# A change to a kernel

A Trainium2 kernel in raw Bass. Each change is traced through the code before it is run; then its result is given, and at the end why.

## The inputs

From the reference program:

~~~python
D_MODEL = 1024
BATCH = 1
SEQ = 512
DEPTH = 1
HEAD_DIM = 64
DSA_HEADS = 8
DIFF_HEADS = 4
DIFF_DIM = 64
IDX_HEADS = 8
IDX_DIM = 64
TOPK_MAX = 256
D_FF = 4 * D_MODEL
ROPE_THETA = 10000.0
EPS = 1e-6
Q_BLOCK = 128
NEG = -1e30
DSA_W = DSA_HEADS * HEAD_DIM
DIFF_W = DIFF_HEADS * 2 * DIFF_DIM
MIX_W = DSA_W + DIFF_W
IN_SIZES = (DSA_W, DSA_W, DSA_W,
            IDX_HEADS * IDX_DIM, IDX_DIM, IDX_HEADS,
            DIFF_W, DIFF_W, DIFF_W)
IN_COLS = int(sum(IN_SIZES))
SPLIT_POINTS = tuple(int(v) for v in np.cumsum(IN_SIZES)[:-1])
f32 = jnp.float32
N_HEADS_ATTN = 8
N_KV_HEADS = 2
HEAD_DIM_ATTN = 64
ATTN_GROUP = N_HEADS_ATTN // N_KV_HEADS
WINDOW = 128
ATTN_BLOCK = WINDOW
N_REL_BUCKETS = 32
REL_MAX_DISTANCE = 128
N_HEADS_MLSTM = 4
HEAD_DIM_MLSTM = 128
MLSTM_CHUNK = 64
CONV_WIDTH = 5
ATTN_Q_W = N_HEADS_ATTN * HEAD_DIM_ATTN
ATTN_KV_W = N_KV_HEADS * HEAD_DIM_ATTN
MLSTM_W = N_HEADS_MLSTM * HEAD_DIM_MLSTM
MLSTM_GATE_W = 2 * 2 * N_HEADS_MLSTM
def setup_inputs(seed=0):
    out = dict(first_inputs(seed))
    for name, value in second_inputs(seed + 1).items():
        if name != "x":
            out[name + "_2"] = value
    return out
def setup_inputs(seed=0):
    import zlib
    import numpy as np
    out = dict(_drawn_inputs(seed))
    spreads = {}
    factors = {'g_post_mix': 2.721,
     'g_pre_mlp': 2.857,
     'g_post_mlp': 2.903,
     'lambda_q1': 8.0,
     'norm1_g_2': 8.0,
     'attn_q_gain_2': 8.0,
     'attn_k_gain_2': 8.0,
     'attn_sink_2': 8.0,
     'rel_bias_table_2': 2.926,
     'mlstm_conv_b_2': 64.0,
     'mlstm_out_gain_2': 8.0,
     'merge_b_2': 8.0,
     'norm2_g_2': 4.714,
     'b_router_group_2': 5.27,
     'b_router_expert_2': 7.163}
    for name, (base, spread) in spreads.items():
        noise = np.random.default_rng([zlib.crc32(name.encode()), seed]).standard_normal(out[name].shape)
        drawn = base * np.exp(spread * noise) if base else spread * noise
        out[name] = __import__('jax').numpy.asarray(drawn.astype(out[name].dtype))
    for name, factor in factors.items():
        out[name] = (out[name] * factor).astype(out[name].dtype)
    return out
~~~

## The kernel

This version passes the check below. Parts that the changes do not touch are left out, as marked.

~~~python
import math
from contextlib import ExitStack
import numpy as np
import concourse.bass as bass
from concourse import mybir
F32 = mybir.dt.float32
I32 = mybir.dt.int32
ALU = mybir.AluOpType
ACT = mybir.ActivationFunctionType
AX = mybir.AxisListType
P = 128
D = 1024
SEQ = 512
NT = SEQ // P
KT = D // P
# ... lines 16 to 24 left out
LAM_INIT = 0.8 - 0.6 * math.exp(-0.3 * 0)
CONV = 5
DM = 128
MROWS = 36
NE, NG, EPG = 32, 4, 8
BLK = 64
NBLK = -(-SEQ // BLK)
N_SMALL = 15
MAXJOBS = 2 * SEQ // BLK
TURN = 5
ROUND = 1.5 * 2.0 ** 23
FIXED = 4
DOUBLE_AT = (6, 12, 18, 24)
DOUBLES = len(DOUBLE_AT)
STATIC = NE + DOUBLES
BLOCKS = STATIC + MAXJOBS + 2
def block_order():
    plain = iter(range(FIXED + DOUBLES, NE))
    order = []
    for q in range(NE):
        if q in DOUBLE_AT:
            t = DOUBLE_AT.index(q)
            order += [(q, FIXED + t), (q, NE + t)]
        else:
            order.append((q, q if q < FIXED else next(plain)))
# ... lines 50 to 62 stand in the diff
    order = list(dict.fromkeys(uses))
    order.remove(FIXED_DOWN)
    return order[:N_PLACES] + [FIXED_DOWN] + order[N_PLACES:]
LOADS = by_first_use(piece_uses())
GIVEN_UP = list(dict.fromkeys(reversed(piece_uses())))[::-1]
SPLIT = LOADS[N_PLACES:N_PLACES + 2]
PLACE = {m: m for m in LOADS[:N_PLACES]}
COUNT = {m: 1 for m in LOADS[:N_PLACES]}
FOLLOWS = {}
for at, m in enumerate(LOADS[N_PLACES:]):
    FOLLOWS[m] = GIVEN_UP[at]
    PLACE[m] = PLACE[FOLLOWS[m]]
    COUNT[m] = COUNT[FOLLOWS[m]] + (2 if m in SPLIT else 1)
QA, KA, VA, QI, KI, WI, QD, KD, VD = 0, 512, 1024, 1536, 2048, 2112, 2120, 2632, 3144
QA2, KVA2, QM, KM, VM, OM, GM, MG = 0, 512, 768, 1280, 1792, 2304, 2816, 2832
def build(nc, io, out):
    ctx = ExitStack()
    with ctx:
        def sb(name, shape, dt=F32):
            return ctx.enter_context(nc.sbuf_tensor(name, shape, dt))
        def sem(name):
            return ctx.enter_context(nc.semaphore(name))
        ps = ctx.enter_context(nc.psum_tensor("ps", [P, 8, 512], F32))
        W = sb("W", [P, 8 * 4096 + 8 * 516])
        ring = [W[:, s * 4096:(s + 1) * 4096] for s in range(2)]
# ... lines 88 to 253 left out
        r_gm, r_low, r_v1, r_v2, r_dv, r_x2 = (work(NT) for _ in range(6))
        r_gd, r_ge, r_eq4, r_hg = (work(NT, NG) for _ in range(4))
        r_e, r_e2, r_eq8, r_h1, r_h2 = (work(NT, EPG) for _ in range(5))
# ... lines 257 to 259 left out
        r_two, r_jobs, r_near, r_far = (work(NE) for _ in range(4))
        r_one, r_ord, r_neg, r_move = (work(NE - FIXED) for _ in range(4))
# ... lines 262 to 305 left out
        gb_load = sem("gb_load")
# ... lines 307 to 320 left out
        lam_dot, lam_exp = sem("lam_dot"), sem("lam_exp")
        score_done, masked, negmax = sem("score_done"), sem("masked"), sem("negmax")
        exp_done, prob_ready = sem("exp_done"), sem("prob_ready")
        probT_done, pt_ready, pv_done = sem("probT_done"), sem("pt_ready"), sem("pv_done")
        o_sq, o_ss, o_std, o_evac = sem("o_sq"), sem("o_ss"), sem("o_std"), sem("o_evac")
        y_done, x_ready = sem("y_done"), sem("x_ready")
        ysumsq, ystd = sem("ysumsq"), sem("ystd")
        gates_raw, gate_abs, gate_rows = sem("gates_raw"), sem("gate_abs"), sem("gate_rows")
        conv_in, conv_done, qk_ready = sem("conv_in"), sem("conv_done"), sem("qk_ready")
        vone_done = sem("vone_done")
        vext_done, va2_done, sig_done = sem("vext_done"), sem("va2_done"), sem("sig_done")
        sq_done, ssb_done, hstd_done, qkn_done, kdup_done = (
            sem("sq_done"), sem("ssb_done"), sem("hstd_done"), sem("qkn_done"), sem("kdup_done"))
        btab_done, bline_ready, bline_store, bias_load = (
            sem("btab_done"), sem("bline_ready"), sem("bline_store"), sem("bias_load"))
        onehot_load = sem("onehot_load")
        grow_done, grow_evac, scan_done, gcol_done, acol_ready, em_ready = (
            sem("grow_done"), sem("grow_evac"), sem("scan_done"), sem("gcol_done"), sem("acol_ready"),
            sem("em_ready"))
        mb_done, nmd_done, wexp_done, qk_done, sw_done, num_done, hsum_done = (
            sem("mb_done"), sem("nmd_done"), sem("wexp_done"), sem("qk_done"), sem("sw_done"),
            sem("num_done"), sem("hsum_done"))
        mnorm_done = sem("mnorm_done")
        gate_sig, u_done = sem("gate_sig"), sem("u_done")
        gate_prod, gate_kept, gate_read = sem("gate_prod"), sem("gate_kept"), sem("gate_read")
        logits_done, r_exp, route_act = sem("logits_done"), sem("r_exp"), sem("route_act")
        h_store = [sem(f"h_store{s}") for s in range(2)]
        sel_ready, rank_done, slots_ready = sem("sel_ready"), sem("rank_done"), sem("slots_ready")
        wr_load, wr_scaled, masks_ready = sem("wr_load"), sem("wr_scaled"), sem("masks_ready")
        last_taken, first_ready, first_cols, first_w = sem("last_taken"), sem("first_ready"), sem("first_cols"), sem("first_w")
        root_ready, row_scaled = sem("root_ready"), sem("row_scaled")
        table_cols, table_rows = sem("table_cols"), sem("table_rows")
        fetches = sem("fetches")
        idT_done, ids_ready, job_ready = sem("idT_done"), sem("ids_ready"), sem("job_ready")
        piece_load = [sem(f"piece_load{p}") for p in range(N_PLACES)]
        first_half = sem("first_half")
        gather = [sem(f"gather{s}") for s in range(2)]
        rows_out, last_rows = sem("rows_out"), sem("last_rows")
        gu_half = [sem(f"gu_half{h}") for h in range(2)]
        down_half = [sem(f"down_half{h}") for h in range(2)]
        idcol_ready = sem("idcol_ready")
        EXPERT = ("xt", "xT", "gu", "silu", "hid", "ht", "hT", "down", "ys")
        ex = {n: sem(f"ex_{n}") for n in EXPERT}
        ov = {n: sem(f"over_{n}") for n in ("wa", "wb", "wd", "half_free")}
        out_store = sem("out_store")
        ASIDE = -1
        G1 = [("rope", 0, c, qiT[:, c, :]) for c in range(4)]
        G1 += [("ki", 1, 0, kiT), ("rope", ASIDE, 0, qdT[:, 0, :])]
        G1 += [("wi", ASIDE, 0, None)]
        N_IDX_FROM = len(G1)
        G1 += [("rope", ASIDE, c, qdT[:, c, :]) for c in range(1, 4)]
        G1 += [("rope", 2, c, kdT[:, c, :]) for c in range(4)]
        G1 += [("val", 3, i, vd[:, i, :]) for i in range(NT)]
        BESIDE1 = len(G1)
        for chunk, dst in ((4, qaT), (5, kaT)):
            G1 += [("rope", chunk, c, dst[:, c, :]) for c in range(4)]
        G1 += [("val", 6, i, va[:, i, :]) for i in range(NT)]
        def bank1(g):
            return 4 + g % 4 if g < BESIDE1 else 4 + g % 2
        def count1(g, kinds):
            return sum(G1[n][0] in kinds for n in range(g + 1))
        def piece(a):
            return (BESIDE1 + a // 2, a % 2) if a < 24 else None
        def group_over(a):
            return piece(a)[0] if a >= 0 and piece(a) and piece(a)[1] else None
        b = C_P2
        G2 = [("vm", b, i) for i in range(NT)]
        C_GATES = b + 1
        G2 += [("knorm", b + 1, 0), ("va2", b + 1, 0), ("va2", b + 1, 1)]
        G2 += [("qnorm", b + 2, c) for c in range(4)]
        BESIDE = len(G2)
        G2 += [("conv", b + 3, c) for c in range(4)] + [("conv", b + 4, c) for c in range(4)]
# ... lines 393 to 446 left out
        for half in range(2):
# ... lines 448 to 477 left out
                return up_kept, c + 2
            return up_read, 7 * (c - 1) + READ_BY[PRODUCTS[p - 1]]
        GATE_READ = dict(P2=1, P6=2, P3=4, P7=5, P4=7)
        def gate_bank(n):
            return 5 if n < 14 else 4 + (n - 14) % 4
        DOWN_BANK = dict(P1=0, P2=1, P5=2, P6=3, P3=4, P7=5, P4=6)
        T_PRE, T_MIX, T_MLP, T_N1, T_BR, T_N2 = range(6)
        NORM = {T_PRE: 0, T_MLP: 1, T_N1: 2, T_N2: 3}
        def turn_bank(n, i, half):
            if n in (T_MIX, T_MLP):
                return 2 + half
            if n == T_PRE:
                return (2 * i + half) % 7
            if n == T_BR:
                return i
            return (2 * i + half) % 4
        TURNS1 = [(T_MIX, 0), (T_MIX, 1), (T_MIX, 2), (T_MLP, 0), (T_MIX, 3), (T_MLP, 1), (T_MLP, 2), (T_MLP, 3)]
        def turned_by(n, i):
            if n in (T_MIX, T_MLP):
                return 8 + sum(len(turned_halves(a)) for a, _ in TURNS1[:TURNS1.index((n, i)) + 1])
            return {T_PRE: 0, T_N1: 20, T_BR: 28, T_N2: 32}[n] + len(turned_halves(n)) * (i + 1)
        def turned_halves(n):
            return (1,) if n in (T_MIX, T_BR) else (0, 1)
        def out_bank(i):
# ... lines 502 to 508 stand in the diff
        def given_up(m):
            q, j = divmod(FOLLOWS[m], 3)
            return ex["down" if j == 2 else "gu"], last_of(q) + 1
        assert STATIC % 2 == 0
        block = ctx.enter_context(nc.Block())
        @block.sync
        def _(sp):
            for i in range(NT):
                sp.dma_start(x[:, i, :], io["x"][0, i * P:(i + 1) * P, :]).then_inc(x_load[i], 16)
            def load(c, src):
                if c >= 2:
                    sp.wait_ge(*chunk_done[c - 2])
                k, n = src.shape[1], src.shape[2]
                dst = kv_view(c) if c == C_GATES else ring_view(c, k, n)
                sp.dma_start(dst, src).then_inc(ring_load[c % 2], 16)
            def up_cols(at):
                return io["w_up"][0][:, at].rearrange("(k p) c -> p k c", p=P)
            for c in range(2):
                load(c, chunks[c])
            def bcast(src):
                return src.partition_broadcast(P)
            smalls = []
            def small_in(dst, src):
                smalls.append(dst)
# ... lines 533 to 578 left out
            for half in range(2):
# ... lines 580 to 584 left out
                wa = ring[c % 2][:, 0:2048].rearrange("p (k n) -> p k n", k=4)
                wm = ring[c % 2][:, 2048:4096].rearrange("p (k n) -> p k n", k=4)
                for kv, sm in enumerate((ring_load[c % 2], branch_load)):
                    sp.dma_start(wa[64 * kv:64 * kv + 64], io["w_branch_attn_2"][0][256 * kv:256 * kv + 256, cols]
# ... lines 589 to 600 left out
            fixed(6)
            sp.wait_ge(w_sums, 85)
            sp.wait_ge(y_done, 18 + 2 * WO.index("M5"))
            fixed(3)
            fixed(4)
            sp.wait_ge(t_sums, 45)
            sp.wait_ge(y_done, 18 + 2 * WO.index("M3"))
            fixed(7)
            sp.wait_ge(y_done, 18 + 2 * WO.index("M7"))
            fixed(5)
            for i in range(NT):
                sp.wait_ge(x_ready, WO_FINAL[i])
                sp.dma_start(out[0, i * P:(i + 1) * P, :], x[:, i, :]).then_inc(out_store, 16)
            sp.wait_ge(y_done, 18 + 2 * WO.index("M6"))
            fixed(8)
            sp.wait_ge(logits_done, 5)
            fixed(9)
            sp.wait_ge(row_scaled, NT)
            sp.wait_ge(out_store, 16 * NT)
            sp.wait_ge(first_cols, 2)
            fixed(10)
            def expert_at(q):
                at = next(b for r, b in ORDER if r == q) - FIXED
                return sp.value_load(placed[0:1, at:at + 1], min_val=0, max_val=NE - 1)
            def part_of(m, which, half):
                k = weights(m).shape[1] // 2
                ks = slice(k * half, k * (half + 1))
                return sp.dma_start(weights(m)[:, ks, :], source[m % 3][which][:, ks, :])
            sp.wait_ge(first_half, 1)
            part_of(SPLIT[0], SPLIT[0] // 3, 0).then_inc(piece_load[PLACE[SPLIT[0]]], 16)
            sp.wait_ge(job_ready, 1)
            which = {FIXED: expert_at(FIXED)}
            part_of(SPLIT[1], which[FIXED], 0).then_inc(piece_load[PLACE[SPLIT[1]]], 16)
            sp.wait_ge(ex["gu"], 1)
            part_of(SPLIT[0], SPLIT[0] // 3, 1).then_inc(piece_load[PLACE[SPLIT[0]]], 16)
            part_of(SPLIT[1], which[FIXED], 1).then_inc(piece_load[PLACE[SPLIT[1]]], 16)
            for m in LOADS[N_PLACES + 2:]:
                q, j = divmod(m, 3)
                if q not in which:
                    which[q] = expert_at(q)
                sp.wait_ge(*given_up(m))
                if m not in HALVED:
                    sp.dma_start(weights(m), source[j][which[q]]).then_inc(piece_load[PLACE[m]], 16)
                elif j == 2:
                    for half in range(2):
                        part_of(m, which[q], half).then_inc(down_half[half], 16)
                elif j == 0:
                    sp.wait_ge(*given_up(m + 1))
                    for half in range(2):
                        for g in range(2):
                            part_of(m + g, which[q], half).then_inc(gu_half[half], 16)
            n = sp.value_load(njobs[0:1, 0:1], min_val=0, max_val=MAXJOBS)
            with sp.If(n > 0):
                with sp.Fori(0, n) as j:
                    which = sp.value_load(jobs[0:1, bass.ds(j, 1)], min_val=0, max_val=NE - 1)
                    sp.wait_ge(ov["half_free"], j + 1)
                    for half, nm_ in enumerate(("wa", "wb")):
                        if half:
                            sp.wait_ge(ex["gu"], j + STATIC)
                        ks = slice(4 * half, 4 * half + 4)
                        for q in range(2):
                            sp.dma_start(again[q][:, ks, :], source[q][which][:, ks, :]).then_inc(ov[nm_], 16)
                    sp.wait_ge(ex["down"], j + STATIC)
                    sp.dma_start(again[2], source[2][which]).then_inc(ov["wd"], 16)
                sp.wait_ge(rows_out, n * 16 + 16 * STATIC)
                sp.sem_inc(fetches, 1)
            sp.wait_ge(rows_out, 16 * STATIC)
            sp.wait_ge(out_store, 16 * NT)
        @block.gpsimd
        def _(pool):
            step = [0]
            def then(ins):
                step[0] += 1
                ins.then_inc(zero_ready, 1)
                pool.wait_ge(zero_ready, step[0])
            pool.memset(epsc[:, :], EPS).then_inc(const_ready, 1)
            for t, v in ((ident, 0.0), (cmask, 0.0), (fmask, 0.0), (ones, 0.0)):
                then(pool.memset(t[:, :], v))
            then(pool.affine_select(out=ident[:, :], in_=ident[:, :], compare_op=ALU.not_equal, fill=1.0,
                                    base=0, pattern=[[-1, P]], channel_multiplier=1))
            then(pool.affine_select(out=cmask[:, 384:512], in_=cmask[:, 384:512], compare_op=ALU.is_ge, fill=NEG,
                                    base=0, pattern=[[-1, P]], channel_multiplier=1))
            then(pool.affine_select(out=fmask[:, :], in_=fmask[:, :], compare_op=ALU.is_ge, fill=NEG,
# ... lines 684 to 694 left out
            pool.dma_start(gb[:, :], io["g_post_mix"].partition_broadcast(P).rearrange("p o d -> p (o d)")).then_inc(gb_load, 16)
# ... lines 696 to 698 left out
            pool.dma_start(gb[:, :], io["g_post_mlp"].partition_broadcast(P).rearrange("p o d -> p (o d)")).then_inc(gb_load, 16)
# ... lines 700 to 714 left out
                if c in (1, 2):
                    pool.wait_ge(gate_prod, 7 * c - 1)
                pool.tensor_tensor(s1_, a21, a22, ALU.add).then_inc(w_sums, 1)
                pool.wait_ge(w_sums, 64 + 4 * c + 1)
                pool.tensor_tensor(s2_, s1_, a11, ALU.subtract).then_inc(w_sums, 1)
                pool.wait_ge(w_sums, 64 + 4 * c + 2)
                pool.tensor_tensor(s4_, a12, s2_, ALU.subtract).then_inc(w_sums, 1)
                pool.wait_ge(gate_prod, 7 * c + 3)
                pool.tensor_tensor(s1_, a11, a21, ALU.subtract).then_inc(w_sums, 1)
                pool.wait_ge(w_sums, 64 + 4 * c + 4)
            b11, b12, b21, b22 = (hT[:, 4 * k:4 * k + 4, 256 * t:256 * t + 256] for k in range(2) for t in range(2))
            pool.wait_ge(pv_done, N_UNITS1 + NT)
            pool.wait_ge(scan_done, 1)
            gate_h_sum(0, b12, b11)
            gate_h_sum(1, b22, gate_h[0])
            gate_h_sum(2, b22, b12)
            gate_h_sum(3, gate_h[1], b21)
            for c in range(3):
                gate_w_sums(c)
            pool.wait_ge(num_done, 8)
            pool.wait_ge(wexp_done, 56)
            gate_w_sums(3)
            pool.wait_ge(hsum_done, 8)
            pool.wait_ge(gate_prod, 20)
            pool.dma_start(row_gain, io["norm2_g_2"][0].rearrange("(p k) -> p k", k=KT)).then_inc(gb_load, 16)
            for dst, name in ((wr[:, :, 0:NG], "w_router_group_2"), (wr[:, :, NG:NG + NE], "w_router_expert_2")):
                pool.dma_start(dst, io[name][0].rearrange("(k p) e -> p k e", p=P), allow_slow_non_contiguous=True
                               ).then_inc(wr_load, 16)
            def out_sum(name, a, b, op):
                pool.tensor_tensor(wo_bsum[name], a, b, op).then_inc(w_sums, 1)
            pool.wait_ge(u_done, 1)
            pool.wait_ge(ring_load[C_WO2 % 2], 16 * (C_WO2 // 2 + 1))
            out_sum("M4", wo_b(1, 0), wo_b(0, 0), ALU.subtract)
            pool.wait_ge(u_done, 8)
            then(pool.memset(allone[:, :], 1.0))
            then(pool.memset(ltri[:, :], 0.0))
            pool.affine_select(out=ltri[:, :], in_=ltri[:, :], compare_op=ALU.is_ge, fill=1.0,
                               base=0, pattern=[[-1, P]], channel_multiplier=1).then_inc(masks_ready, 1)
            nall = NG + NE
            rows_ = slice(0, 64 + nall)
            pool.tensor_tensor(halves_sum, ident[rows_, 0:nall], ident[rows_, 64:64 + nall], ALU.add)
            pool.memset(wr[:, :, nall:], 0.0)
            pool.wait_ge(wr_load, 32)
            pool.tensor_tensor(wr[:, :, 0:nall], wr[:, :, 0:nall], gcol[:, 6, :].unsqueeze(2).broadcast_to([P, KT, nall]), ALU.mult
                               ).then_inc(wr_scaled, 1)
            pool.wait_ge(ring_load[(C_WO2 + 1) % 2], 16 * ((C_WO2 + 1) // 2 + 1))
            out_sum("M3", wo_b(0, 1), wo_b(1, 1), ALU.subtract)
            out_sum("M7", wo_b(1, 0), wo_b(1, 1), ALU.add)
            out_sum("M1", wo_b(0, 0), wo_b(1, 1), ALU.add)
            out_sum("M6", wo_b(0, 0), wo_b(0, 1), ALU.add)
            pool.wait_ge(ids_ready, 1)
            for s in range(2):
                pool.wait_ge(h_store[s], 16 * (NT // 2))
            def gather_tokens(s):
                pool.sem_inc(fetches, 1)
                pool.indirect_dma_start(out=xs[0:BLK, s, :], out_offset=None, in_=h_dram,
                                        in_offset=bass.IndirectOffsetOnAxis(ap=idcol[:, s:s + 1], axis=0),
                                        bounds_check=SEQ - 1, oob_is_err=False).then_inc(gather[s], 16)
            nth = [0]
            def index_column(col_, b):
                nth[0] += 1
                pool.tensor_copy(idcol[:, col_:col_ + 1], row_ids[:, b:b + 1]).then_inc(idcol_ready, 1)
                pool.wait_ge(idcol_ready, nth[0])
            def block_at(n):
                return ORDER[n][1] if n < STATIC else n
            def fetch(n, s, turned):
                if turned > 0:
                    pool.wait_ge(ex["xt"], turned)
                index_column(s, block_at(n))
                gather_tokens(s)
            def add_rows(s):
                pool.sem_inc(fetches, 1)
                pool.indirect_dma_start(out=out[0], out_offset=bass.IndirectOffsetOnAxis(ap=idcol[:, 2 + s:3 + s], axis=0),
                                        in_=ys[0:BLK, s, :], in_offset=None, bounds_check=SEQ - 1, oob_is_err=False,
                                        compute_op=ALU.add).then_inc(rows_out, 16)
            def spread(n):
                last = n == STATIC - 1
# ... lines 792 to 798 stand in the diff
                    index_column(2 + n % 2, block_at(n))
                if n:
                    pool.wait_ge(rows_out, 16 * n)
                add_rows(n % 2)
            for n in range(2, 5):
# ... lines 804 to 809 stand in the diff
            base = nth[0]
            pool.wait_ge(job_ready, 1)
            n = pool.value_load(njobs[0:1, 0:1], min_val=0, max_val=MAXJOBS)
            with pool.If(n > 0):
                with pool.Fori(0, n) as j:
                    pool.wait_ge(ex["xt"], j + STATIC)
                    pool.tensor_copy(idcol[:, 0:1], row_ids[:, bass.ds(j + (STATIC + 2), 1)]).then_inc(idcol_ready, 1)
                    pool.wait_ge(idcol_ready, j * 2 + (base + 1))
                    gather_tokens(0)
                    pool.wait_ge(ex["ys"], j + (STATIC + 1))
                    pool.tensor_copy(idcol[:, 2:3], row_ids[:, bass.ds(j + STATIC, 1)]).then_inc(idcol_ready, 1)
                    pool.wait_ge(idcol_ready, j * 2 + (base + 2))
                    pool.wait_ge(rows_out, j * 16 + 16 * STATIC)
                    add_rows(0)
        @block.tensor
        def _(pe):
            free_when = {}
            def take(*banks):
                for b in banks:
                    if b in free_when:
                        pe.wait_ge(*free_when.pop(b))
            pe.wait_ge(const_ready, 2)
            turns = [0]
            def turn(n, tiles=range(NT)):
                for i in tiles:
# ... lines 835 to 871 left out
            def dense1(g, parts):
                kind, c, j, _ = G1[g]
# ... lines 874 to 938 left out
            def scores(step):
                for un in step:
                    for c, (q, k, _) in enumerate(un["maps"]):
# ... lines 942 to 1201 left out
            def window_pairs():
                def scores(p):
                    if p < 4:
                        pe.wait_ge(qkn_done, 2 + p)
                    for un in PAIRS[p]:
                        m = un["m"]
                        q, k, _ = un["maps"][0]
# ... lines 1209 to 1353 left out
            pe.wait_ge(wr_scaled, 1)
# ... lines 1355 to 1383 left out
            for _ in range(9):
                pe.matmul(ps[:, 6, :], ident[:, :], cmask[:, :], start=True, stop=True)
            pe.wait_ge(masks_ready, 1)
# ... lines 1387 to 1423 left out
            def gate_up(s, w, ks=range(KT)):
                for k in ks:
                    for part in range(2):
                        ins = pe.matmul(ps[64 * part:64 * part + 64, 2, :], xsT[s][:, k, :], w[part][:, k, :],
                                        start=(k == 0), stop=(k == KT - 1))
                if KT - 1 in ks:
                    ins.then_inc(ex["gu"], 1)
                return ins
# ... lines 1432 to 1436 left out
            def down(w, arrived=None):
                for k in range(4):
                    if arrived is not None and k % 2 == 0:
                        pe.wait_ge(arrived[k // 2], 16)
                    for half in range(2):
                        ins = pe.matmul(ps[64 * half:64 * half + 64, 4, :], hidT[:, k, :],
                                        w[:, k, half * 512:(half + 1) * 512], start=(k == 0), stop=(k == 3))
                ins.then_inc(ex["down"], 1)
            def turn_rows(n):
                pe.wait_ge(ex["hid"], n + 1)
                turn_hidden()
            def block_down(n):
                q, _ = ORDER[n]
                pe.wait_ge(ex["hT"], n + 1)
                if n:
                    pe.wait_ge(ex["ys"], n)
                if 3 * q + 2 in HALVED:
                    down(weights(3 * q + 2), down_half)
                else:
                    pe.wait_ge(*loaded(3 * q + 2))
                    down(weights(3 * q + 2))
            for n, (q, _) in enumerate(ORDER):
                s = n % 2
                pe.wait_ge(ex["xT"], n + 1)
                w = [weights(3 * q), weights(3 * q + 1)]
                if 3 * q not in HALVED:
# ... lines 1463 to 1469 stand in the diff
                    turn_tables()
# ... lines 1471 to 1485 stand in the diff
            pe.wait_ge(job_ready, 1)
            n = pe.value_load(njobs[0:1, 0:1], min_val=0, max_val=MAXJOBS)
            with pe.If(n > 0):
                with pe.Fori(0, n) as j:
                    pe.wait_ge(ex["xT"], j + (STATIC + 1))
                    pe.wait_ge(ov["wa"], j * 32 + 32)
                    gate_up(0, again, range(4)).then_inc(ov["half_free"], 1)
                    pe.wait_ge(ov["wb"], j * 32 + 32)
                    gate_up(0, again, range(4, KT))
                    pe.wait_ge(gather[0], j * 16 + (8 * STATIC + 16))
                    turn_tokens(0)
                    turn_rows(j + STATIC)
                    pe.wait_ge(ex["hT"], j + (STATIC + 1))
                    pe.wait_ge(ov["wd"], j * 16 + 16)
                    pe.wait_ge(last_rows, 1)
                    pe.wait_ge(ex["ys"], j + STATIC)
                    down(again[2])
        @block.scalar
        def _(act):
            steps = [0]
            def then(ins):
                steps[0] += 1
                ins.then_inc(ac, 1)
                act.wait_ge(ac, steps[0])
            def sumsq(tmp, src, out_col, done, n_done):
                act.activation(tmp, src, ACT.Square, accum_out=out_col).then_inc(done, 1)
                act.wait_ge(done, n_done)
            def norm(n, i):
                q = 4 * NORM[n] + i
                if n == T_PRE:
                    act.wait_ge(x_load[i], 32 if i == 1 else 16)
                else:
                    act.wait_ge(x_ready, WO_FINAL[i] if n == T_N2 else {T_MLP: 0, T_N1: 4}[n] + i + 1)
                sumsq(scratch if n == T_MLP else ptb[:, :, :], x[:, i, :].rearrange("p (a b) -> p a b", a=2), ss[:, q:q + 1], sumsq_done, q + 1)
# ... lines 1520 to 1554 left out
            def dense1(g):
                kind, _, _, dst = G1[g]
# ... lines 1557 to 1659 left out
            def dense(n):
                nonlocal qn
                kind, _, c = G2[n]
# ... lines 1663 to 1771 left out
            for r in range(8):
                if r < 7:
                    weights_out(r + 1)
                for _ in range(1 + r % 2):
# ... lines 1776 to 1843 left out
            scale_row(3)
            keep_row(3)
            act.wait_ge(idT_done, 1)
            act.activation(first_scale[0:64, 0:1], ps[0:64, 3, 2:3], ACT.Copy)
            act.activation(first_scale[64:128, 0:1], ps[0:64, 3, 0:1], ACT.Copy)
            act.activation(first_scale[0:64, 1:2], ps[64:128, 3, 2:3], ACT.Copy)
            act.activation(first_scale[64:128, 1:2], ps[64:128, 3, 1:2], ACT.Copy).then_inc(first_w, 1)
            act.wait_ge(ex["xT"], 1)
            for k in range(KT):
                ins = act.activation(xsT[1][:, k, :], ps[:, k // 4, (k % 4) * P + BLK:(k % 4 + 1) * P], ACT.Copy,
                                     scale=gcol[:, 6, k:k + 1])
            ins.then_inc(ex["xT"], 1)
            then(act.activation(std[:, 0:1], epsc[:, 0:1], ACT.Silu))
            act.wait_ge(first_w, 1)
            act.wait_ge(slots_ready, 1)
            def hidden_silu(n, scale=None):
                act.wait_ge(ex["gu"], n)
                if scale is None:
                    act.activation(sgate, ps[0:64, 2, :], ACT.Silu).then_inc(ex["silu"], 1)
                else:
                    act.activation(sgate, ps[0:64, 2, :], ACT.Silu, scale=scale).then_inc(ex["silu"], 1)
            def rows(n, s, shared=False):
                act.wait_ge(ex["down"], n)
                ins = act.activation(ys[0:64, s, 0:512], ps[0:64, 4, :], ACT.Copy)
                if not shared:
# ... lines 1869 to 1880 stand in the diff
                with act.Fori(0, n) as j:
                    hidden_silu(j + (STATIC + 1))
                    act.wait_ge(rows_out, j * 16 + 16 * STATIC)
                    rows(j + (STATIC + 1), 0)
        @block.vector
        def _(dve):
            steps = [0]
            def then(ins):
                steps[0] += 1
                ins.then_inc(dv, 1)
                dve.wait_ge(dv, steps[0])
            def bc(col_, n):
                return col_.unsqueeze(len(col_.shape)).broadcast_to(list(col_.shape) + [n])
            turned = [0]
            def take_turned(n, i, halves=None, taken=1):
                for half in halves or turned_halves(n):
                    g = turned[0]
                    turned[0] += 1
                    dve.wait_ge(turn_done, g + 1)
                    src = ps[:, turn_bank(n, i, half), :].rearrange("p (k t) -> p k t", k=4)
                    dst = (yT if n == T_BR else hT)[:, 4 * half:4 * half + 4, i * P:(i + 1) * P]
                    if n == T_BR:
                        then(dve.tensor_tensor(dst, src, bc(gcol[:, 4, 4:8], P), ALU.mult))
                        dve.tensor_tensor(dst, dst, sigT[:, :, i * P:(i + 1) * P], ALU.mult).then_inc(turn_evac, 1)
                    else:
# ... lines 1906 to 1976 left out
            def dense1(g):
                kind, _, _, dst = G1[g]
# ... lines 1979 to 1992 left out
            for g in range(BESIDE1):
# ... lines 1994 to 2017 left out
                if g >= N_IDX_FROM + 2:
                    for _ in range(4 if G1[g][0] == "val" else 2 if g == 9 else 3):
# ... lines 2020 to 2036 left out
            def scores(step):
                for un in step:
                    w = un["w"]
                    for c, (_, _, mask) in enumerate(un["maps"]):
# ... lines 2041 to 2073 left out
            for a in range(N_STEPS + 3):
# ... lines 2075 to 2092 left out
                if a == 28:
                    dve.wait_ge(gb_load, 16)
# ... lines 2095 to 2163 left out
            for _ in weight_sums_up(0):
# ... lines 2165 to 2183 left out
            for c in range(8):
# ... lines 2185 to 2222 left out
                for _ in following:
                    pass
            for n in range(8):
# ... lines 2226 to 2245 left out
                if n == 7:
                    dve.wait_ge(gb_load, 32)
# ... lines 2248 to 2287 left out
            def dense(n):
                nonlocal qn
                kind, _, c = G2[n]
# ... lines 2291 to 2450 left out
            for r in range(8):
# ... lines 2452 to 2456 left out
                for _ in range(1 + r % 2):
# ... lines 2458 to 2570 left out
            dve.wait_ge(masks_ready, 1)
# ... lines 2572 to 2641 left out
                dve.wait_ge(idT_done, 2)
                dve.tensor_copy(slot_weight, ps[0:BLK, 7, BLOCKS:2 * BLOCKS])
                token_ids(row_ids, ps[0:BLK, 7, 0:BLOCKS], id_work).then_inc(ids_ready, 1)
            def turned_tokens(s, n):
                dve.wait_ge(ex["xt"], n)
                for half in range(2):
                    ins = dve.tensor_tensor(xsT[s][:, 4 * half:4 * half + 4, :],
                                            ps[:, half, 0:4 * 96].rearrange("p (k t) -> p k t", k=4)[:, :, 0:BLK],
                                            bc(row_gain[:, 4 * half:4 * half + 4], BLK), ALU.mult)
                ins.then_inc(ex["xT"], 1)
            def hidden(e, weight):
                dve.wait_ge(ex["silu"], e + 1)
                dve.wait_ge(ex["gu"], e + 1)
                dve.scalar_tensor_tensor(out=hid.rearrange("r (k p) -> r p k", k=4), in0=sgate.rearrange("r (p k) -> r p k", k=4),
                                         scalar=weight, in1=ps[64:128, 2, :].rearrange("r (p k) -> r p k", k=4),
                                         op0=ALU.mult, op1=ALU.mult).then_inc(ex["hid"], 1)
            def turned_hidden(n):
                dve.wait_ge(ex["ht"], n)
                dve.tensor_copy(hidT, ps[:, 6, 0:256].rearrange("p (k t) -> p k t", k=4)).then_inc(ex["hT"], 1)
            def place_choice(c):
                four = slice(NT * c, NT * (c + 1))
                at = block_tok[:, four, :]
                then(dve.tensor_tensor(at, bc(r_blk[:, four], BLOCKS), iot[:, 0:BLOCKS].unsqueeze(1).broadcast_to([P, NT, BLOCKS]),
                                       ALU.is_equal))
                then(dve.tensor_tensor(block_weight[:, four, :], at, bc(wpos[:, c, :], BLOCKS), ALU.mult))
                dve.tensor_tensor(at, at, bc(tokid[:, c, :], BLOCKS), ALU.mult)
                dve.tensor_tensor(place_hot[:, four, :], bc(r_slot[:, four], BLK),
                                  iot[:, 0:BLK].unsqueeze(1).broadcast_to([P, NT, BLK]), ALU.is_equal).then_inc(slots_ready, 1)
            dve.wait_ge(gb_load, 48)
            place_choice(0)
            for n, (_, b) in enumerate(ORDER):
                hidden(n, first_scale[64:128, n:n + 1] if n < 2 else slot_weight[:, b:b + 1])
                if n:
                    turned_tokens(1 - n % 2, n)
                turned_hidden(n + 1)
                if n == 0:
                    place_choice(1)
                    all_rows()
            dve.wait_ge(ex["down"], STATIC)
            dve.wait_ge(rows_out, 16 * (STATIC - 2))
            dve.tensor_copy(ys[0:64, (STATIC - 1) % 2, 512:1024], ps[64:128, 4, :]).then_inc(last_rows, 1)
            n = dve.value_load(njobs[0:1, 0:1], min_val=0, max_val=MAXJOBS)
            with dve.If(n > 0):
                with dve.Fori(0, n) as j:
                    hidden(j + STATIC, slot_weight[:, bass.ds(j + STATIC, 1)])
                    turned_tokens(0, j + STATIC)
                    turned_hidden(j + (STATIC + 1))
_INS = ["x", "w_in", "w_out", "w_up", "w_down", "g_pre_mix", "g_post_mix", "g_pre_mlp", "g_post_mlp",
        "g_diff_sub", "lambda_q1", "lambda_k1", "lambda_q2", "lambda_k2", "norm1_g_2", "w_in_2",
        "attn_q_gain_2", "attn_k_gain_2", "attn_sink_2", "rel_bias_table_2", "mlstm_conv_w_2",
        "mlstm_conv_b_2", "mlstm_gate_b_2", "mlstm_out_gain_2", "w_branch_attn_2", "w_branch_mlstm_2",
        "merge_b_2", "w_out_2", "norm2_g_2", "w_router_group_2", "b_router_group_2",
        "w_router_expert_2", "b_router_expert_2", "w_expert_gate_2", "w_expert_up_2", "w_expert_down_2"]
def shape_constants():
    inv = (1.0 / (np.float32(10000.0) ** (np.arange(0, HD, 2, dtype=np.float32) / np.float32(HD)))).astype(np.float32)
    ang = (np.arange(SEQ, dtype=np.float32)[None, :] * inv[:, None]).astype(np.float32)
    cos, sin = np.cos(ang), np.sin(ang)
# ... lines 2699 to 2721 left out
~~~

## The check

Each version is built for the chip and then run in the instruction-level simulator with its race detector on. The run must end, and the outputs must be finite and agree with the reference within bounds. A version can fail by a data race, a semaphore race, a deadlock, NaN or inf, wrong values, a read of memory that it has not written, or a refusal by the build. The simulator fills memory that was never written with NaN and refuses most reads of bytes that still belong to an earlier tile.

## Change 1, to the kernel above

~~~diff
--- before.py
+++ after.py
@@ -50,13 +50,16 @@
     return order
 ORDER = block_order()
 N_PLACES = 11
-HALVED = (3 * NE - 3, 3 * NE - 2, 3 * NE - 1)
+REUSED = NE - 2
+EARLY = NE - 3
+HALVED = (3 * REUSED, 3 * REUSED + 1, 3 * NE - 3, 3 * NE - 2, 3 * NE - 1)
 FIXED_DOWN = 3 * FIXED - 1
 def piece_uses():
     experts = [q for q, _ in ORDER]
     uses = [(0, 1), (2,), (3 * experts[1], 3 * experts[1] + 1)]
     for q, behind in zip(experts[2:], experts[1:]):
-        uses += [(3 * q, 3 * q + 1), (3 * behind + 2,)]
+        gate_up, down = (3 * q, 3 * q + 1), (3 * behind + 2,)
+        uses += [down, gate_up] if behind == EARLY else [gate_up, down]
     uses.append((3 * experts[-1] + 2,))
     return [m for use in uses for m in use]
 def by_first_use(uses):
@@ -502,7 +505,6 @@
             return 0 if i == 2 else 4
         def last_of(q):
             return max(n for n, (r, _) in enumerate(ORDER) if r == q)
-        REUSED = NE - 2
         again = [weights(3 * REUSED + j) for j in range(3)]
         def loaded(m):
             return piece_load[PLACE[m]], 16 * COUNT[m]
@@ -792,7 +794,6 @@
                 if last:
                     pool.wait_ge(rows_out, 16 * (n - 1))
                     index_column(2 + n % 2, block_at(n))
-                    fetch(STATIC + 1, 0, STATIC - 1)
                     pool.wait_ge(last_rows, 1)
                 pool.wait_ge(ex["ys"], n + 1)
                 if not last:
@@ -804,6 +805,8 @@
                 fetch(n, n % 2, n - 3)
             pool.wait_ge(out_store, 16 * NT)
             for n in range(STATIC):
+                if n == STATIC - 2:
+                    fetch(STATIC + 1, 0, STATIC - 1)
                 spread(n)
                 if n + 5 <= STATIC:
                     fetch(n + 5, (n + 5) % 2, n + 2)
@@ -1463,7 +1466,7 @@
                     pe.wait_ge(*loaded(3 * q))
                     pe.wait_ge(*loaded(3 * q + 1))
                 else:
-                    pe.wait_ge(gu_half[0], 32)
+                    pe.wait_ge(gu_half[0], 32 * (q - REUSED + 1))
                 half_done = gate_up(s, w, range(4))
                 if n == 0:
                     half_done.then_inc(first_half, 1)
@@ -1471,15 +1474,15 @@
                 if n == last_of(REUSED):
                     half_done.then_inc(ov["half_free"], 1)
                 if 3 * q in HALVED:
-                    pe.wait_ge(gu_half[1], 32)
+                    pe.wait_ge(gu_half[1], 32 * (q - REUSED + 1))
                 gate_up(s, w, range(4, KT))
                 if n:
                     pe.wait_ge(gather[1 - s], 16 * ((n + 1) // 2))
                     turn_tokens(1 - s)
-                if n > 1:
+                if n > 1 and ORDER[n - 1][0] != EARLY:
                     block_down(n - 1)
                 turn_rows(n)
-                if n == 0 or n == STATIC - 1:
+                if n == 0 or n == STATIC - 1 or q == EARLY:
                     block_down(n)
                 if n == 0:
                     all_slots()
@@ -1869,12 +1872,15 @@
                     ins = act.activation(ys[0:64, s, 512:1024], ps[64:128, 4, :], ACT.Copy)
                 ins.then_inc(ex["ys"], 1)
             for n in range(STATIC + 1):
-                if n < STATIC:
+                early = n and ORDER[n - 1][0] == EARLY
+                if n < STATIC and not early:
                     hidden_silu(n + 1, first_scale[0:64, n:n + 1] if n < 2 else None)
                 if n:
                     if n > 2:
                         act.wait_ge(rows_out, 16 * (n - 2))
                     rows(n, (n - 1) % 2, n == STATIC)
+                if early:
+                    hidden_silu(n + 1)
             act.wait_ge(job_ready, 1)
             n = act.value_load(njobs[0:1, 0:1], min_val=0, max_val=MAXJOBS)
             with act.If(n > 0):
~~~

### Trace

1. The diff, hunk by hunk.
- Top: `REUSED = 30` and `EARLY = 29` become module constants. `HALVED` goes from (93, 94, 95) to (90, 91, 93, 94, 95). `piece_uses` puts piece 89 before 90, 91. LOADS, GIVEN_UP, FOLLOWS, PLACE and COUNT change with it.
- Build: the local `REUSED` is removed.
- Pool: `fetch(STATIC + 1, 0, STATIC - 1)` leaves `spread(35)` and stands before `spread(34)`. It touches idcol column 0, xs slot 0, `gather[0]` and `idcol_ready`.
- PE: the `gu_half[h]` waits become `32 * (q - REUSED + 1)`. `block_down(33)` moves from iteration 34 to the end of iteration 33 (bank 4, `ex["down"]`).
- ACT: at n = 34, `rows(34)` comes before `hidden_silu(35)`.

2. Positions. STATIC = 36. The doubles at 6, 12, 18 and 24 give q24 at n 27 and 28, q25 at 29, q26 at 30, q27 at 31, q28 at 32, q29 at 33, q30 at 34 and q31 at 35.

3. Load tables. The last ten LOADS (indices 86 to 95) are 87, 88, 86, 89, 90, 91, 93, 94, 92, 95. GIVEN_UP[75..84] is 76, 74, 78, 79, 77, 81, 82, 80, 84, 85. So 89 follows 79, 90 follows 77, 91 follows 81, 93 follows 82, 94 follows 80, 92 follows 84 and 95 follows 85. Is a halved piece's `piece_load` count needed by a later piece? FOLLOWS reaches only GIVEN_UP[84] = 85, so nothing follows 90 or 91. The count never reached on that place is never waited for.

4. Is any place overwritten early? By `given_up`, 86 and 89 wait gu >= 31, the last use of q26's gate/up. 90 waits down >= 30, and through `given_up(m + 1)` gu >= 32. 93 waits gu >= 32, and for 94 down >= 31. 92 and 95 wait gu >= 33. `ex["down"]` still rises in block order: iteration 33 does blocks 32 and 33, iteration 34 none, iteration 35 blocks 34 and 35. Each wait names the last reader of its place.

5. PE `block_down(33)` waits hT >= 34 and ys >= 33. hT 34 comes from `turned_hidden(34)` in DVE iteration 33. ys 33 comes from ACT's `rows(33)`, which needs down >= 33, given by `block_down(32)` just before. Bank 4 is thus read before the rewrite. hidT is rewritten only after ht >= 35, and PE issues that turn after `block_down(33)`. No cycle appears here.

6. ACT at n = 34: `rows(34)` needs rows_out >= 512 and down >= 34. The first is `spread(31)`, the second comes from iteration 33. Then `hidden_silu(35)` waits gu >= 35. DVE `hidden(34)` waits silu >= 35, and PE's `turn_rows(34)` waits for that. Neither `spread(31)` nor `block_down(33)` needs silu 35, so progress continues.

7. Pool: `fetch(37, 0, 35)` waits xt >= 35, which PE gives in iteration 35 after `gate_up(35)` and after gather[0] >= 16 * 18 = 288. Those 18 gathers are blocks 2, 4, ..., 36, so block 36's gather has finished reading idcol column 0 and its rows in xs have been turned. Could xt 35 depend on `spread(34)`, which now stands behind it? PE reaches it before `block_down(34)`. ACT's `rows(35)` needs rows_out >= 528, from `spread(32)`, and `rows(36)` needs 544, from `spread(33)`. All precede the new fetch. The overflow wait 8 * 36 + 16 = 304 is the nineteenth gather, so the counts agree. `nth` is counted through `index_column`, and `base` is taken after the loop.

8. Reuse: `half_free` still follows `gate_up(s, w, range(4))` at n = 34. "wa" then writes only k 0..3 of 90 and 91, while the second half reads k 4..7. Those bytes are disjoint.

9. `gu_half`. For m = 90 the sync engine issues four DMAs: `part_of(m + g, which[q], half).then_inc(gu_half[half], 16)`. gu_half[0] gains 32 and gu_half[1] gains 32. For m = 93 the same lines add another 32 to each. PE waits `gu_half[0] >= 32` at n = 34 and 64 at n = 35. Can q31's increments meet the wait meant for q30?

10. What stands between the two groups on the sync queue: m = 91 waits gu >= 32, already met. m = 93 waits gu >= 32, also met, then down >= 31 for 94. down = 31 is `block_down(30)`, performed in PE iteration 31. Neither is a wait for the DMAs of 90 and 91, nor for a reader of them. The first reader is `gate_up` at n = 34, three blocks later. So both groups may be in flight together, with eight DMAs adding to two semaphores.

11. Does the common issuing queue order their completion? The Trainium skill's page on DMA bandwidth and descriptors says completion is not FIFO per issuing engine. It also says two in-flight DMAs sharing a semaphore can let the earlier threshold pass before the earlier data has landed. With 90's first half at 16 and one of 93's DMAs at 16, gu_half[0] is 32 while 91's first half is missing. The same holds for gu_half[1]. Only the total of 64 is safe.

12. Could another wait on PE before n = 34 cover pieces 90 and 91? `xT >= 35` concerns tokens. `loaded(...)` is skipped for halved pieces and concerns other places' semaphores. Piece 92's own `piece_load` is waited only later, after `gate_up` at n = 34. Nothing closes it. The other printed double uses of a semaphore either wait for the total (`wr_load` 32, `h_store`, both parts of each SPLIT piece) or issue the next load after the previous one was consumed (`piece_load`, `gather`, `rows_out`). Before the change only one group used `gu_half`, so 32 was its total.

13. Weighing. Moved down, silu order, moved fetch and load table all hold. The fault is the shared pair `gu_half[0]` and `gu_half[1]`: `pe.wait_ge(gu_half[0], 32)` for q30 can be met by increments of q31's loads. The ambiguity is in the ordering itself, whatever the simulated timing. A possible read of unlanded weights in `gate_up` at n = 34 is its consequence, so the semaphore race should be reported ahead of a data race. Some chance remains that a detector treats one queue's completions as ordered. The forecast is a semaphore race.

Verdict before the run: it fails with a semaphore race (chance of passing: 12 in 100).

### Result

The version failed with a semaphore race.

~~~text
SemaphoreRace: PE (I-6614) waits for semaphore $237 gu_half0 >= 32, which can be met by SP (I-711) (incremented it to 16), SP (I-712) (incremented it to 32) and also by SP (I-735) (incremented it to 48), SP (I-736) (incremented it to 64): on hardware the wait may pass after either.
~~~

## Trying a fix

Steps 9 to 11 found it: I-711 and I-712 are q30's first-half DMAs, I-735 and I-736 q31's, all on `gu_half[0]`. The groups need separate counts. By declaration order `out_store` is likely $255, so q30's halves use idle `piece_load` semaphores; `gu_half[1]` is mended alike.

~~~diff
--- before.py
+++ after.py
@@ -509,4 +509,9 @@
         def loaded(m):
             return piece_load[PLACE[m]], 16 * COUNT[m]
+        def half_loaded(q, half):
+            if q == REUSED:
+                m = 3 * q + half
+                return piece_load[PLACE[m]], 16 * (COUNT[m] + 1)
+            return gu_half[half], 32
         def given_up(m):
             q, j = divmod(FOLLOWS[m], 3)
@@ -651,5 +656,5 @@
                     for half in range(2):
                         for g in range(2):
-                            part_of(m + g, which[q], half).then_inc(gu_half[half], 16)
+                            part_of(m + g, which[q], half).then_inc(half_loaded(q, half)[0], 16)
             n = sp.value_load(njobs[0:1, 0:1], min_val=0, max_val=MAXJOBS)
             with sp.If(n > 0):
@@ -1467,5 +1472,5 @@
                     pe.wait_ge(*loaded(3 * q + 1))
                 else:
-                    pe.wait_ge(gu_half[0], 32 * (q - REUSED + 1))
+                    pe.wait_ge(*half_loaded(q, 0))
                 half_done = gate_up(s, w, range(4))
                 if n == 0:
@@ -1475,5 +1480,5 @@
                     half_done.then_inc(ov["half_free"], 1)
                 if 3 * q in HALVED:
-                    pe.wait_ge(gu_half[1], 32 * (q - REUSED + 1))
+                    pe.wait_ge(*half_loaded(q, 1))
                 gate_up(s, w, range(4, KT))
                 if n:
~~~

Each half of 90 and 91 adds 32 to its own `piece_load`, whose previous total is 16 * (COUNT - 1), so the wait is for 16 * (COUNT + 1). The waits for 77 and 81 precede down 30 and gu 32, which sync awaits, and nothing follows 90 or 91. q31 alone uses `gu_half`. The risks are a wrong count on the borrowed places and a hidden fault in the moved fetch or down; the traced orders make both small. Chance of passing: 88 in 100.

The patched version passed the check.

The run confirms that separate counts for q30 and q31 close the race; the patched version was not run on a chip. The patch cures the fault. It adds no wait and gives up neither the overlap of the two loads nor any part of the change. The count of 256 semaphores behind the borrowing was never tested, since no run declared two more. The half-1 lines and the moved fetch were tested only together with the rest.

## Why change 1 failed

The rule comes from the Trainium skill's page on DMA and from the message: completion is not FIFO per issuing engine, and two DMAs in flight on one semaphore can meet the earlier threshold before the earlier data has landed.

On a chip, weights that have not arrived could therefore be multiplied; not run. In the passing kernel only 93 and 94 used `gu_half`, so the wait asked for its total.

The trace in hindsight. The forecast was right. Steps 9 to 11 decided it. Step 12 says how the other printed double uses are guarded but does not list `gb_load`, and the lines between its first loads are left out, so that survey was incomplete. The result settles the doubt in step 13 whether a detector takes one queue's completions as ordered: here it does not. The patched version keeps the moved down projection, the silu order, the moved fetch and the new load order, and it passed, which bears out steps 3 to 8 for the simulator as far as its inputs reach. Whether they make any overflow job is not printed, so the run need not have exercised the overflow wait in step 7 or the reuse in step 8.

To carry over. When a change sends a second group of DMAs through a semaphore that had one, check that the second group is issued only after a wait on the first group's full count. If it is not, the lower threshold, 32 here, does not show that the first group has landed, even on one issuing queue; only the total, 64, shows that both have.
